# A change to a kernel

A Trainium2 kernel in raw Bass. Each change is traced through the code before it is run; then its result is given, and at the end why.

## The inputs

From the reference program:

~~~python
D_MODEL = 1024
BATCH = 1
SEQ = 256
DEPTH = 1
CTX_LEN = 256
GRID_W = 64
N_MIXERS = 2
EPS = 1e-6
N_MOD = 6
HG_EXPAND = 128
HG_HEADS = D_MODEL // HG_EXPAND
HG_DV = D_MODEL // HG_HEADS
HG_CHUNK = 64
N_HG_PROJ = 5
POOL_WINDOWS = (2, 4, 8, 16)
POOL_GROUPS = len(POOL_WINDOWS)
POOL_GDIM = D_MODEL // POOL_GROUPS
N_EXPERTS = 16
N_EXPERT_GROUPS = 4
EXPERTS_PER_GROUP = N_EXPERTS // N_EXPERT_GROUPS
TOP_K = 2
D_EXPERT = 256
DEPTH_2 = 4
CHUNK = 64
N_MIXERS_2 = 3
N_RET = (DEPTH_2 + 2) // 3
N_CONV = (DEPTH_2 + 1) // 3
N_SB = DEPTH_2 // 3
RET_HEADS = 4
RET_DK = D_MODEL // RET_HEADS
RET_DV = 2 * D_MODEL // RET_HEADS
ROPE_BASE = 10000.0
CONV_WIDTH = 31
SB_HEADS = 16
SB_DH = D_MODEL // SB_HEADS
SB_BLOCK = 128
D_FF = 4 * D_MODEL
_drawn_inputs = setup_inputs
def setup_inputs(seed=0):
    out = dict(first_inputs(seed))
    for name, value in second_inputs(seed + 1).items():
        if name != "x":
            out[name + "_2"] = value
    return out
def setup_inputs(seed=0):
    import zlib
    import numpy as np
    out = dict(_drawn_inputs(seed))
    spreads = {}
    factors = {'ctx': 3.501,
     'c_ctx': 4.236,
     'hg_lb_fwd': 2.786,
     'hg_lb_bwd': 2.729,
     'ret_q_norm_2': 3.88,
     'ret_k_norm_2': 3.925,
     'ret_gn_w_2': 4.004,
     'ret_gn_b_2': 7.964,
     'conv_pw1_b_2': 8.0,
     'conv_dw_b_2': 5.817,
     'conv_ln_w_2': 5.491,
     'conv_ln_b_2': 8.0,
     'conv_pw2_b_2': 7.091,
     'sb_q_norm_2': 8.0,
     'sb_k_norm_2': 26.847,
     'final_norm_2': 8.208}
    for name, (base, spread) in spreads.items():
        noise = np.random.default_rng([zlib.crc32(name.encode()), seed]).standard_normal(out[name].shape)
        drawn = base * np.exp(spread * noise) if base else spread * noise
        out[name] = __import__('jax').numpy.asarray(drawn.astype(out[name].dtype))
    for name, factor in factors.items():
        out[name] = (out[name] * factor).astype(out[name].dtype)
    return out
~~~

## The kernel

This version passes the check below. Parts that the changes do not touch are left out, as marked.

~~~python
from contextlib import ExitStack
import concourse.bass as bass
from concourse import mybir
F32 = mybir.dt.float32
F32R = mybir.dt.float32r
I32 = mybir.dt.int32
ALU = mybir.AluOpType
ACT = mybir.ActivationFunctionType
AX = mybir.AxisListType.X
MUL, ADD, SUB = ALU.mult, ALU.add, ALU.subtract
D = 1024
EPS = 1e-6
NEG = -1e30
NR, NS = 3, 4
# ... lines 15 to 30 left out
class Signal:
    def __init__(self, name, sem, table, counted):
        self.name, self.sem, self.table, self.n, self.counted = name, sem, table, 0, counted
# ... lines 34 to 37 left out
    def also(self, *event):
        if event:
            self.table[event] = self.n
    def at(self, *event):
        return self.sem, self.table[event] if self.counted else 1
    def last(self):
        return self.sem, self.n
class Landed:
    def __init__(self, sem):
        self.sem, self.n = sem, 0
    def __call__(self):
        self.n += 16
        return self.sem, 16
    def all(self, n):
        return self.sem, 16 * n
class Banks:
    def __init__(self, signals, place, freed):
        self.signals, self.place, self.freed = signals, place, freed
        self.turn, self.now = {}, {}
    def hold(self, pe, bank, *use):
        for name, value in self.freed.get(self.now.get(bank), ()):
            pe.wait_ge(self.signals[name].sem, value)
        self.now[bank] = use
        self.place[use] = bank
        return bank
    def next(self, pe, group, *use):
        k = self.turn.get(group, 0)
        self.turn[group] = k + 1
        return self.hold(pe, group[k % len(group)], *use)
    def of(self, *use):
        return self.place.get(use, 0)
    def free(self, use, *signals):
# ... lines 70 to 76 stand in the diff
    def plan(w, k0, nk, n0, nn):
        items.append((w[128 * k0:128 * (k0 + nk), n0:n0 + nn].rearrange("(k p) n -> p k n", p=128), nk, nn))
    def cols(w, n0, count):
        for j in range(count):
            plan(w, 0, 8, n0 + 256 * j, 256)
# ... lines 82 to 99 stand in the diff
        plan(wi, 4, 4, 1024 + 512 * c, 512)
    gate(0)
    gate(1)
# ... lines 103 to 151 left out
    for j in range(4):
        cols(I["sb_w_in_2"][0], 256 * j, 1)
        cols(I["sb_w_in_2"][0], 1024 + 256 * j, 1)
    rows(I["sb_w_out_2"][0], 8)
# ... lines 156 to 162 stand in the diff
        sb = lambda n, s, d=F32: ctx.enter_context(nc.sbuf_tensor(n, s, d))
        values = table.setdefault("values", {})
        signals = {}
        def signal(name):
            signals[name] = Signal(name, sem(name), values.setdefault(name, {}), "counted" in table)
            return signals[name]
        prj, trn, mm = signal("pe_project"), signal("pe_transpose"), signal("pe_product")
        whi_, ahi, aps, act = signal("act_weight_hi"), signal("act_hi"), signal("act_evacuate"), signal("act_other")
        wlv, vlo, vps, xr, vec = (signal("dve_weight_lo"), signal("dve_lo"), signal("dve_evacuate"),
                                  signal("dve_residual"), signal("dve_other"))
# ... lines 173 to 179 stand in the diff
        s_out = sem("out_landed")
        banks = Banks(signals, table.setdefault("place", {}), table.setdefault("freed", {}))
        bank = [ctx.enter_context(nc.psum_tensor(f"bank{i}", [128, 512], F32)) for i in range(8)]
        X = [sb(f"X{i}", [128, D])[:, :] for i in range(2)]
        raw = [sb(f"raw{i}", [128, 2048]) for i in range(NR)]
        whi = [sb(f"whi{i}", [128, 2048], F32R) for i in range(NS)]
        wlo = [sb(f"wlo{i}", [128, 2048], F32R) for i in range(NS)]
        HH, HL = sb("HH", [128, 4096], F32R), sb("HL", [128, 4096], F32R)
        YH, YL = sb("YH", [128, 2048], F32R), sb("YL", [128, 2048], F32R)
        CST = sb("CST", [128, C_END])
# ... lines 190 to 193 left out
        RBC = sb("RBC", [128, 256])
        MR = sb("MR", [4, 512])
        GI = sb("GI", [1, 8], I32)
        G1B, G2B = sb("G1B", [128, D]), sb("G2B", [128, D])
        ar = lambda o, n: ARENA[:, o:o + n]
        ident, ones, blk = CST[:, 0:128], CST[:, 128:256], CST[:, 256:384]
        f32 = lambda ap: ap.bitcast(F32)
# ... lines 201 to 209 stand in the diff
                turns = [NR, NR + 1] + turns
            if i == base["ret", 0]:
                turns = [t for t in turns if t < NR]
            turns.append(turns.pop(0))
            place.append(turns[-1])
# ... lines 215 to 228 stand in the diff
            r = 0
# ... lines 230 to 236 stand in the diff
        H8 = [eight(h[:, 0:2048]) for h in (HH, HL)]
        H16 = [eight(h[:, :]) for h in (HH, HL)]
        HX, HC = [h[:, :, 0:256] for h in H16], [h[:, :, 256:512] for h in H16]
        Y8 = [eight(h[:, :]) for h in (YH, YL)]
        eps = SM[:, 0:1]
# ... lines 242 to 255 stand in the diff
        rbc2 = twice(RBC[:, :])
        LB, LB1 = SM[:, 18:34], SM[:, 34:50]
        QO = eight(ar(0, 2048))
# ... lines 259 to 264 left out
        SC = [ar(12800 + 512 * i, 512) for i in range(2)]
        kd2 = two(ar(13824, 512))
# ... lines 267 to 272 stand in the diff
        HRS = SM[:, 50:54]
        PL = [ar(640 * i, 640) for i in range(2)]
# ... lines 275 to 355 left out
        def sync_program(sp):
            state, moe = {}, base["moe"]
            def load(i):
                if i >= len(items):
                    return
                src, nk, nn = items[i]
                if i == moe + 47:
                    sp.wait_ge(*vec.at("chosen"))
                    state["group"] = sp.value_load(GI[0:1, 0:1], min_val=0, max_val=3)
# ... lines 365 to 371 stand in the diff
            def load_mod(n):
                c, half = 4 + n // 2, n % 2
                if n >= 12:
# ... lines 375 to 386 stand in the diff
                src = I["w_mod"][0][512 * half:512 * half + 512, 512 * c:512 * c + 512]
                sp.dma_start(w.rearrange("p (k n) -> p k n", k=4), src.rearrange("(k p) n -> p k n", p=128)).then_inc(
# ... lines 389 to 413 stand in the diff
                    for n in range(12, 16):
                        load_mod(n)
                if i == moe + 15:
                    sp.wait_ge(*mm.at("mod_late", 11, 1))
                    sp.dma_start(FG, I["final_g"].rearrange("(o n) -> o n", o=1).to_broadcast([128, 1024])).then_inc(
                        *fgl())
                if i == moe + NR + 2:
                    sp.wait_ge(*xr.at("x", "hg", 0))
                    sp.dma_start(RW, I["router_w"].rearrange("(k p) e -> p k e", p=128)).then_inc(*router())
                    sp.dma_start(RB, I["router_b"].rearrange("(o e) -> o e", o=1).to_broadcast([128, 16])).then_inc(
                        *router())
                    sp.dma_start(G2B[:, :], bm[0:1, 5120:6144].to_broadcast([128, 1024])).then_inc(*gateb())
                    sp.dma_start(ar(8576, 776), I["consts"][:, C_MOE:C_MOE + 776]).then_inc(*router())
                for r in range(2):
                    if i == base["ret", r] + NR + 2:
                        quiet(BEFORE["ret", r])
                        sp.dma_start(ar(8192, 2048), I["consts"][:, C_RET:C_RET + 2048]).then_inc(*retc[r]())
                if i == base["conv"] + NR + 2:
                    quiet(BEFORE["conv"])
                    sp.dma_start(BO, I["conv_pw2_b_2"].to_broadcast([128, 1024])).then_inc(*convc())
                if i == base["sb"] + NR + 2:
                    quiet(BEFORE["sb"])
                    sp.dma_start(MSK, I["consts"][:, C_SB:C_SB + 384]).then_inc(*sbc())
                load(i)
            quiet(("ffn", 3))
            sp.dma_start(FN, I["final_norm_2"].rearrange("(o n) -> o n", o=1).to_broadcast([128, 1024])).then_inc(*finl())
            for i in range(2):
                sp.wait_ge(*vec.at("final", i))
                sp.dma_start(out[0, 128 * i:128 * i + 128, :], XN[i]).then_inc(s_out, 16)
            sp.wait_ge(s_out, 32)
        def tensor_program(pe):
            state = {"next": 0, "late": 0}
            def take():
# ... lines 447 to 457 stand in the diff
                return pe.matmul(ps, ll, rh, start=False, stop=stop)
            def proj_b(use, acts=None, n=256, ready=None, group=RING):
                a = acts or H8
                bs = [banks.next(pe, group, "b", use, m) for m in range(n // 256)]
                i, w = take()
                for k in range(8):
                    if ready is not None and k % 2 == 0:
                        pe.wait_ge(*(vlo, plo)[k // 2 % 2].at("n", ready, k // 2))
# ... lines 466 to 473 left out
                x.then_inc(*prj("item", i))
                prj.also("b", use)
            def proj_a(stage, acts, k0, begin, end):
# ... lines 477 to 489 left out
                x.then_inc(*prj("item", i))
# ... lines 491 to 494 left out
            def columns(k):
                src, n, off = pt[k]
                b = banks.next(pe, RING, "columns", k)
                pe.transpose(bank[b][:, 0:n], src[0:n, :], ident[0:n, 0:n]).then_inc(*trn("columns", k))
            def rms_rows(stage):
                banks.hold(pe, 0, "rms", stage)
                pe.wait_ge(*vec.at("rstd", stage))
                for i in range(2):
# ... lines 503 to 514 stand in the diff
                            x = pe.transpose(bank[b][:, 256 * m + 128 * i:256 * m + 128 * i + 128],
                                             xs[i][:, 128 * k:128 * k + 128], ident)
# ... lines 517 to 538 stand in the diff
                b = banks.next(pe, RING, "mod_cols", c)
                pe.wait_ge(*pmod.at("sums", c))
                if c // 2 in slot:
                    for k in range(4):
                        x = pe.matmul(bank[b][:, k:k + 1], acc[:, 128 * k:128 * k + 128], ones[:, 0:1], start=True, stop=True)
                else:
                    x = pe.matmul(bank[b][:, :], ones, acc, start=True, stop=True)
                x.then_inc(*trn("mod_cols", c))
            def unit_scores(u):
# ... lines 548 to 557 left out
                for h in range(2):
# ... lines 559 to 562 left out
                    x.then_inc(*trn("kdt", u, h))
# ... lines 564 to 613 left out
            def spread(p, b):
                banks.hold(pe, b, "hg_spread", p)
                pe.wait_ge(*vec.at("hg_scales", p))
                for h in range(2):
                    for t in range(2):
                        n = 2 * h + t
                        x = pe.matmul(bank[b][:, 128 * n:128 * n + 128], HRS[:, n:n + 1].to_broadcast([128, 128]), ident,
                                      start=True, stop=True)
                x.then_inc(*mm("hg_spread", p))
            def hgrn():
# ... lines 624 to 648 stand in the diff
                        for m in range(4):
                            if half == 0:
                                banks.hold(pe, m, "v", c, m)
                            for k in range(4):
                                q = 4 * half + k
                                cc = slice(128 * m, 128 * m + 128)
# ... lines 655 to 666 stand in the diff
                    p = READ_OUT.get(u)
                    unit_scores(u)
# ... lines 669 to 678 left out
                for j in range(4):
                    pe.wait_ge(*vlo.at("hg_y", j))
# ... lines 681 to 1052 left out
            ffn(2)
            ret(1)
            ffn(3)
# ... lines 1056 to 1078 stand in the diff
            def rstd(stage):
                ac.wait_ge(*vec.at("mean2", stage))
                ac.activation(ST[:, 12:14], ST[:, 10:12], ACT.Sqrt, bias=eps, scale=1.0 / D).then_inc(*act("rms", stage))
            def norm(stage, dst, shifted=False, late=False, ft=FT):
                if not late:
                    rstd(stage)
                for q in range(4):
                    ac.wait_ge(*(vec if shifted else vps).at("ft", stage, q))
                    ac.copy(dst[0][:, 2 * q:2 * q + 2, :], ft[:, 2 * q:2 * q + 2, :]).then_inc(*ahi("n", stage, q))
# ... lines 1088 to 1092 left out
            def unit_gate(u):
                p, d = u // 2, u % 2
                ac.wait_ge(*prj.at("b", ("z", u)))
                if u:
                    ac.wait_ge(*trn.at("kdt", u - 1, 1))
# ... lines 1098 to 1110 left out
            def unit_vec(u):
                d = u % 2
                last = 63 if d == 0 else 0
# ... lines 1114 to 1124 left out
            def products(n):
                ac.wait_ge(s_mod[n % 4], 16 * (n // 4 + 1))
                w = MRAW[n % 4].rearrange("p (k n) -> p k n", k=4)
                for k in range(4):
                    x = 4 * (n % 2) + k
                    ac.mul(w[:, k, :], w[:, k, :], cs[:, x, 0:1]).then_inc(*act("products", n))
            def hgrn():
                for k in range(1, 5):
                    load_rows(ac, k, rows)
                ac.wait_ge(*vps.at("columns", 0))
# ... lines 1135 to 1157 stand in the diff
                for j in range(4):
                    take()
                    ac.wait_ge(*prj.at("b", ("q", j)))
# ... lines 1161 to 1176 stand in the diff
                        banks.free(("v", c, m), aps)
                take()
# ... lines 1179 to 1181 left out
                def squares(p):
                    ac.wait_ge(*vps.at("hg_out", p))
                    ac.activation(HSQ, QO[:, 2 * p:2 * p + 2, :], ACT.Square).then_inc(*act("hg_sq", p))
# ... lines 1185 to 1192 left out
                def high(p):
                    s = slice(2 * p, 2 * p + 2)
                    ac.wait_ge(*vec.at("hg_y", p))
                    ac.copy(Y8[0][:, s, :], QO[:, s, :]).then_inc(*ahi("hg_y", p))
                for u in range(8):
                    p = READ_OUT.get(u)
                    ac.wait_ge(*trn.at("kdt", u, 0))
                    b = banks.of("kdt", u, 0)
                    ac.copy(KDT[:, 0, :, :], bank[b][:, :]).then_inc(*aps("kdt", u))
# ... lines 1202 to 1224 left out
            def moe():
                def mod_rows(c):
                    ac.wait_ge(*mm.at("mod_late", c, 1))
                    ac.copy((MR[:, :], G1B[0:4, 0:512])[c - 10], bank[(0, 2)[c - 10]][0:4, :]).then_inc(
                        *act("mod_rows", c))
                    banks.free(("mod_rows", c), act)
                def modulated(b, piece):
                    bk = banks.of("gather", b, piece)
                    ac.wait_ge(*mm.at("gather", b, piece))
                    if b:
                        ac.wait_ge(*vlo.at("h", b - 1, piece))
                    for k in range(4 * piece, 4 * piece + 4):
                        o = 128 * (k % 4)
                        ac.activation(FTB[:, 128 * k:128 * k + 128], bank[bk][:, o:o + 128], ACT.Identity,
                                      scale=MS[:, 16 + k:17 + k], bias=sh2[:, k:k + 1]).then_inc(*act("ftb", b, piece))
                    banks.free(("gather", b, piece), act)
# ... lines 1241 to 1251 left out
                def square(q):
# ... lines 1253 to 1258 left out
                    ac.copy(FT[:, 2 * q:2 * q + 2, :], bank[b][:, :]).then_inc(*aps("ft", "moe", q))
# ... lines 1260 to 1348 left out
                    ac.activation(SQ2[h8 % 2], bank[b][:, :], ACT.Square).then_inc(*aps("square", st, h8))
# ... lines 1350 to 1461 left out
                    ac.activation(SQ3[n % 2], bank[b][:, :], ACT.Square).then_inc(*aps("square", "sb", n))
# ... lines 1463 to 1522 left out
            ffn(3)
            rstd("final")
# ... lines 1525 to 1542 stand in the diff
            def columns(k):
                _, n, off = pt[k]
                b = banks.of("columns", k)
                ve.wait_ge(*trn.at("columns", k))
                ve.tensor_copy(PRM[:, off:off + n], bank[b][:, 0:n]).then_inc(*vps("columns", k))
                banks.free(("columns", k), vps)
            def rstd(stage, before, at=0):
                ve.wait_ge(*act.at("x2", before, at + 3))
                p = ST[:, at:at + 4].rearrange("p (i h) -> p i h", h=2)
                ve.tensor_tensor(ST[:, 10:12], p[:, :, 0], p[:, :, 1], ADD).then_inc(*vec("mean2", stage))
                ve.wait_ge(*act.at("rms", stage))
                ve.reciprocal(ST[:, 8:10], ST[:, 12:14]).then_inc(*vec("rstd", stage))
            def rms_rows(stage, before, at=0):
                rstd(stage, before, at)
                ve.wait_ge(*mm.at("rms", stage))
                ve.tensor_copy(RBC[:, :], bank[0][:, 0:256]).then_inc(*vps("rms", stage))
                banks.free(("rms", stage), vps)
                ve.wait_ge(*vps.last())
            def norm(stage, scale, shift, dst, before, at=0, late=False, ft_free=None):
                if not late:
                    rms_rows(stage, before, at)
                if ft_free == "moe":
                    ve.wait_ge(*ahi.at("h", 4, 1))
                elif ft_free is not None:
                    ve.wait_ge(*plo.at("n", ft_free, 3))
                def low_part(q):
                    kk = slice(2 * q, 2 * q + 2)
                    ve.wait_ge(*ahi.at("n", stage, q))
                    ve.tensor_tensor(dst[1][:, kk, :], FT[:, kk, :], f32(dst[0][:, kk, :]), SUB).then_inc(
                        *vlo("n", stage, q))
                for q in range(4):
                    b = banks.of("norm", stage, q)
                    ve.wait_ge(*trn.at("norm", stage, q))
                    for m in range(2):
                        k = 2 * q + m
                        src, sc = bank[b][:, 256 * m:256 * m + 256], scale[:, k:k + 1]
# ... lines 1579 to 1583 left out
                            x.then_inc(*vps("ft", stage, q))
# ... lines 1585 to 1612 left out
            def mod_cols(c):
                which, half = c // 2, c % 2
# ... lines 1615 to 1620 left out
                    ve.tensor_copy(TM, bank[b][:, 0:16]).then_inc(*vps("mod_cols", c))
# ... lines 1622 to 1627 left out
                    ve.tensor_tensor(o[:, :, 0], bank[b][:, 0:4], bb[:, :, 0], ADD).then_inc(*vps("mod_cols", c))
# ... lines 1629 to 1632 left out
                    ve.tensor_tensor(g, g, bank[b][:, :], ADD).then_inc(*vps("mod_cols", c))
                    banks.free(("mod_cols", c), vps)
            def unit_vec(u):
# ... lines 1636 to 1652 left out
                ref, last = (31, 63) if d == 0 else (32, 0)
# ... lines 1654 to 1672 left out
            def unit_scores(u):
# ... lines 1674 to 1682 left out
                ve.wait_ge(*trn.at("kdt", u, 1))
                ve.tensor_copy(KDT[:, 1, :, :], bank[b][:, :]).then_inc(*vps("kdt", u))
                banks.free(("kdt", u, 1), vps)
            def unit_state(u):
# ... lines 1687 to 1689 left out
                ve.wait_ge(*mm.at("state", u))
# ... lines 1691 to 1694 left out
                for n, c in enumerate(order):
                    for h in range(2):
                        b, o = (bs[2], 256 * h + 128 * (n // 2)) if c % 2 else (bs[h], 128 * (n + 1))
                        ve.wait_ge(vec.sem, vec.n - 1)
                        ve.scalar_tensor_tensor(SA[:, h, n + 1, :], SA[:, h, n, :],
                                                DEC[:, 8 * d + 4 * h + c:8 * d + 4 * h + c + 1], bank[b][:, o:o + 128],
                                                MUL, ADD).then_inc(*vec("state", u))
                for n in range(3):
                    banks.free(("state", u, n), vec)
            def hgrn():
                columns(0)
                ve.wait_ge(*act.at("cs"))
# ... lines 1707 to 1713 stand in the diff
                        ve.tensor_tensor(ft[:, 2 * q:2 * q + 2, :], two(bank[b][:, :]), rbc2, MUL).then_inc(
                            *vps("hat", stage, q))
# ... lines 1716 to 1721 stand in the diff
                def low_part(v, q):
                    stage, ft, dst = (("hg_x", FT, HX), ("hg_c", FTC, HC))[v]
                    kk = slice(2 * q, 2 * q + 2)
# ... lines 1725 to 1752 stand in the diff
                    mx, e0, e1 = SM[:, 50:58], SM[:, 58:66], SM[:, 66:74]
# ... lines 1754 to 1772 stand in the diff
                        ve.tensor_copy(VT[:, m, 512 * c:512 * c + 512], bank[m][:, :]).then_inc(*vps("v", c, m))
# ... lines 1774 to 1780 stand in the diff
                unit_vec(0)
                take()
                def mean(p):
                    b = banks.of("hg_sums", p)
# ... lines 1785 to 1787 left out
                def gated(p):
                    y = QO[:, 2 * p:2 * p + 2, :]
                    ve.wait_ge(*aps.at("g", p))
                    ve.scalar_tensor_tensor(y, y, prm("hg_gnorm", 0), two(HSG), MUL, MUL).then_inc(*vec("hg_gated", p))
# ... lines 1792 to 1794 left out
                def scaled(p):
# ... lines 1796 to 1800 left out
                    ve.wait_ge(*ahi.at("hg_y", p))
                    ve.tensor_tensor(Y8[1][:, y, :], QO[:, y, :], f32(Y8[0][:, y, :]), SUB).then_inc(*vlo("hg_y", p))
# ... lines 1803 to 1860 left out
                    ve.tensor_copy(FT[:, 2 * q:2 * q + 2, :], two(bank[b][:, :])).then_inc(*vps("ft", "moe", q))
# ... lines 1862 to 1934 left out
                ve.tensor_copy(CW[:, 0:4], bank[3][:, 0:4]).then_inc(*vps("weights"))
# ... lines 1936 to 1965 left out
                        ve.tensor_copy(CW[:, 4:20], bank[3][:, 260:276]).then_inc(*vps("weights"))
# ... lines 1967 to 2253 left out
            ve.wait_ge(*vec.last())
            ve.wait_ge(*finl.all(1))
            for i in range(2):
                ve.scalar_tensor_tensor(XN[i], X[i][:, :], ST[:, 8 + i:9 + i], FN, MUL, MUL).then_inc(*vec("final", i))
        def pool_program(po):
            def norm(stage, dst, ft=FT):
                for q in (1, 3):
                    kk = slice(2 * q, 2 * q + 2)
                    po.wait_ge(*ahi.at("n", stage, q))
                    po.tensor_tensor(dst[1][:, kk, :], ft[:, kk, :], f32(dst[0][:, kk, :]), SUB).then_inc(
                        *plo("n", stage, q))
            def own(ins):
                ins.then_inc(*pmod())
                po.wait_ge(*pmod.last())
            def row_sums(c):
                acc = MACC[c % 2]
                tiles = [MRAW[(2 * c - 8 + half) % 4] for half in range(2)]
                po.wait_ge(*act.at("products", 2 * c - 7))
# ... lines 2272 to 2274 left out
                if c >= 6:
                    po.wait_ge(*trn.at("mod_cols", c - 2))
                own(po.tensor_tensor(acc, tiles[0][:, 0:512], tiles[0][:, 512:1024], ADD))
# ... lines 2278 to 2284 stand in the diff
                norm(stage, H8)
        sync_program(nc.sync)
# ... lines 2287 to 2348 left out
~~~

## The check

Each version is built for the chip and then run in the instruction-level simulator with its race detector on. The run must end, and the outputs must be finite and agree with the reference within bounds. A version can fail by a data race, a semaphore race, a deadlock, NaN or inf, wrong values, a read of memory that it has not written, or a refusal by the build. The simulator fills memory that was never written with NaN and refuses most reads of bytes that still belong to an earlier tile. The race detector takes semaphore waits and drains, with what follows from them, as order. Queue order serves between TensorE's matmuls and transposes, except in the row-tile case below; on another engine it does not order a compute instruction's write after an earlier compute instruction's read, whatever the distance. It also counts as data races, when nothing orders them, two engines on one PSUM bank and 32-partition quadrant, reads included; two matmuls from different row tiles of one tiling mode into one bank and quadrant; and two Pool instructions in which different Q7 cores both read or both write the same 16 partitions, the cores being counted from each operand's start partition. A wait on an engine's compute instruction covers its earlier compute instructions. Most reads of SBUF or PSUM bytes last written under another tensor's name are refused, padding included.

## Change 1, to the kernel above

~~~diff
--- before.py
+++ after.py
@@ -70,7 +70,8 @@
         self.freed[use] = [(s.name, s.n) for s in signals]
 RING, SIDE = (4, 5, 6, 7), (1, 2, 3)
 OUT_GATE = (4, 6, 7, 7)
-MOD_SUMS = ((4,), (5,), (6,), (7,), (8, 9))
+MOD_FIRST = (0, 2, 1, 3)
+MOD_SUMS = ((4,), (5,), (6,), (7,), (8,), (9,))
 READ_OUT = {4: 0, 6: 1, 7: 2}
 def weights(I):
     items, base = [], {}
@@ -82,18 +83,11 @@
     def rows(w, nk, n0=0):
         for j in range(nk // 2):
             plan(w, 2 * j, 2, n0, 1024)
-    wm, wi = I["w_mod"][0], I["hg_w_in"][0]
-    whole = set()
-    def mod(c):
-        whole.update((len(items), len(items) + 1))
-        plan(wm, 0, 4, 512 * c, 512)
-        plan(wm, 4, 4, 512 * c, 512)
+    wi = I["hg_w_in"][0]
     def gate(u):
         cols(wi, 2048 + 1024 * (u % 2) + 256 * (u // 2), 1)
     def mark(name):
         base[name] = len(items)
-    for c in range(4):
-        mod(c)
     cols(wi, 0, 4)
     for c in range(2):
         plan(wi, 0, 4, 1024 + 512 * c, 512)
@@ -156,7 +150,7 @@
     ffn(2)
     ret(1)
     ffn(3)
-    return items, base, whole
+    return items, base
 def build(nc, I, out, table):
     with ExitStack() as ctx:
         sem = lambda n: ctx.enter_context(nc.semaphore(n))
@@ -173,7 +167,9 @@
         plo, pmod = signal("pool_lo"), signal("pool_modulation")
         s_mod = [sem(f"mod{i}_landed") for i in range(4)]
         s_ld = [sem(f"raw{i}_landed") for i in range(NR + 2)]
+        s_modf = [sem(f"mod_first{i}_landed") for i in range(4)]
         first, rows, xin, consts = (Landed(sem(n)) for n in ("first_landed", "rows_landed", "x_landed", "consts_landed"))
+        cin = Landed(sem("ctx_landed"))
         gateb, router, fgl = (Landed(sem(n)) for n in ("gate_landed", "router_landed", "final_g_landed"))
         retc = [Landed(sem(f"ret{i}_landed")) for i in range(2)]
         convc, sbc, finl = (Landed(sem(n)) for n in ("conv_landed", "sb_landed", "final_landed"))
@@ -201,9 +197,7 @@
         two = lambda ap: ap.rearrange("p (m n) -> p m n", m=2)
         eight = lambda ap: ap.rearrange("p (k n) -> p k n", k=8)
         twice = lambda ap: ap.rearrange("p (m n) -> p m n", m=1).to_broadcast([128, 2, 256])
-        items, base, whole = weights(I)
-        split_items = [i for i in range(len(items)) if i not in whole]
-        turn_of = {i: n for n, i in enumerate(split_items)}
+        items, base = weights(I)
         place, held, had, turns, newest = [], [], [], list(range(NR)), {}
         for i in range(len(items)):
             if i == base["moe"] + 7:
@@ -215,14 +209,6 @@
             held.append(newest.get(turns[-1]))
             newest[turns[-1]] = i
             had.append(place.count(turns[-1]))
-        due, n = [], NS - 1
-        for i in range(len(items)):
-            before = sum(1 for j in split_items[:n] if j < i)
-            due.append([])
-            while (n < len(split_items) and n < before + NS
-                   and all(w < i for w in whole if w <= split_items[n] - NR)):
-                due[i].append(n)
-                n += 1
         wlow = lambda i: wlv.at("w", i)
         col, pt, at = {}, [], 0
         for k, group in enumerate(PARAMS):
@@ -230,7 +216,7 @@
             for what, n in group:
                 col.setdefault(what, at + r)
                 r += n
-            pt.append((ar(5000 if k == 0 else 7000 + 128 * k, 128), r, at))
+            pt.append((ar(2048 + 128 * k, 128), r, at))
             at += r
         prm = lambda name, i, n=1: PRM[:, col[name] + i:col[name] + i + n]
         XC = [ar(12288 + 1024 * i, 1024) for i in range(2)]
@@ -242,14 +228,14 @@
         RW, RB, LT = ar(12544, 128), ar(12672, 16), SM[:, 176:192]
         XN = [ar(1024 * i, 1024) for i in range(2)]
         TMPA = [XN[1][:, 512 * i:512 * i + 512] for i in range(2)]
-        FT, FTC = eight(ar(2048, 2048)), eight(ar(8192, 2048))
+        FT, FTC = eight(ar(2048, 2048)), eight(ar(4096, 2048))
         ST = SM[:, 160:176]
         cs = SM[:, 2:18].rearrange("p (v k) -> p k v", v=2)
         CSv = CS[:, :].rearrange("p (k v) -> p k v", v=4)
         MODT = SM[:, 80:144].rearrange("p (v t) -> p v t", t=16)
         TM = SM[:, 208:224]
         slot = {0: 0, 1: 1, 3: 2, 4: 3}
-        MRS = [MR[:, :], ar(5400, 512)[0:4, :]]
+        MRS = [MR[:, :], G2B[0:4, 512:1024]]
         MS = SM[:, 224:256]
         sh1 = MODT[:, 0, :].rearrange("p (t v) -> p v t", v=2)
         sh2 = MODT[:, 2, :].rearrange("p (t v) -> p v t", v=2)[:, 0, :]
@@ -267,6 +253,8 @@
         DEC = SM[:, 144:160]
         HSQ, HSG = ar(9216, 512), ar(9728, 512)
         MRAW = [ar(o, 2048) for o in (10240, 6144, 8192, 12288)]
+        MFIRST = [r[:, :] for r in raw[0:3]] + [ar(o, 2048) for o in (0, 10240, 6144, 8192, 4096)]
+        HXX = ar(14336, 512)
         MACC = [ar(14336, 512), G2B[:, 0:512]]
         raw += [ar(12688, 2048), ar(5632, 2048)]
         MLATE = [ar(o, 2048) for o in (4352, 6400, 10240, 12688)]
@@ -365,7 +353,9 @@
                 if moe + 47 <= i < moe + 60 and i != moe + 49:
                     src = src(state["group"])
                 if held[i] is not None:
-                    sp.wait_ge(*(prj.at("item", held[i]) if held[i] in whole else wlow(held[i])))
+                    sp.wait_ge(*wlow(held[i]))
+                elif i < NR:
+                    sp.wait_ge(*prj.at("mod_rows", MOD_FIRST[i // 2]))
                 elif place[i] >= NR:
                     sp.wait_ge(*mm.at("mod_late", 11, 1))
                 sp.dma_start(raw[place[i]][:, :].rearrange("p (k n) -> p k n", k=nk), src).then_inc(s_ld[place[i]], 16)
@@ -375,12 +365,9 @@
                     sp.wait_ge(*mm.at("out", 7))
                 elif n >= 4:
                     sp.wait_ge(*pmod.at("tile", n - 4))
-                elif n == 1:
-                    sp.wait_ge(*vps.at("columns", 4))
-                elif n == 2:
-                    sp.wait_ge(*vlo.at("n", "hg_c", 2))
-                    sp.wait_ge(*plo.at("n", "hg_c", 3))
-                elif n == 3:
+                elif n < 3:
+                    sp.wait_ge(*prj.at("mod_rows", MOD_FIRST[2 + n // 2]))
+                else:
                     sp.wait_ge(*trn.at("norm", "hg_c", 3))
                     sp.wait_ge(*act.at("x2", "hg_c", 7))
                 w = MRAW[n % 4] if n < 12 else MLATE[n - 12]
@@ -389,25 +376,38 @@
                     s_mod[n % 4], 16)
             def quiet(stage):
                 sp.wait_ge(*xr.at("x", stage, 3))
+            def load_first(j):
+                for half in range(2):
+                    w = I["w_mod"][0][512 * half:512 * half + 512, 512 * MOD_FIRST[j]:512 * MOD_FIRST[j] + 512]
+                    sp.dma_start(MFIRST[2 * j + half].rearrange("p (k n) -> p k n", k=4),
+                                 w.rearrange("(k p) n -> p k n", p=128)).then_inc(s_modf[j], 16)
             sp.dma_start(CST[:, C_ID:C_ID + 128], I["consts"][:, C_ID:C_ID + 128]).then_inc(*first())
             load_rows(sp, 0, first)
-            for i in range(NR):
-                load(i)
+            load_first(0)
+            load_first(1)
             for i in range(2):
                 sp.dma_start(X[i], I["x"][0, 128 * i:128 * i + 128, :]).then_inc(*xin())
+            load_first(2)
+            load_first(3)
+            load(0)
             for i in range(2):
-                sp.dma_start(XC[i], I["ctx"][0, 128 * i:128 * i + 128, :]).then_inc(*xin())
-            for i in range(NR, 13):
-                load(i)
+                sp.dma_start(XC[i], I["ctx"][0, 128 * i:128 * i + 128, :]).then_inc(*cin())
+            load(1)
             load_mod(0)
             load_mod(1)
+            load(2)
+            load_mod(2)
+            load(3)
+            load_mod(3)
+            for i in range(4, 6):
+                load(i)
             sp.dma_start(CST[:, 128:], I["consts"][:, 128:C_END]).then_inc(*consts())
             bm = I["b_mod"]
             sp.dma_start(G1B[:, :], bm[0:1, 2048:3072].to_broadcast([128, 1024])).then_inc(*gateb())
             sp.dma_start(LT, I["consts"][:, C_LT:C_LT + 16]).then_inc(*router())
-            for i in range(13, len(items)):
-                if i == 14 or 16 <= i < 20:
-                    n = 2 if i == 14 else 2 * i - 28
+            for i in range(6, len(items)):
+                if 6 <= i < 10:
+                    n = 2 * i - 8
                     load_mod(n)
                     load_mod(n + 1)
                 if i == moe + 2:
@@ -447,11 +447,8 @@
                 i = state["next"]
                 state["next"] += 1
                 nk = items[i][1]
-                if i in whole:
-                    pe.wait_ge(s_ld[place[i]], 16 * had[i])
-                    return i, [raw[place[i]][:, :].rearrange("p (k n) -> p k n", k=nk)]
                 pe.wait_ge(*wlow(i))
-                return i, [w[turn_of[i] % NS][:, :].rearrange("p (k n) -> p k n", k=nk) for w in (whi, wlo)]
+                return i, [w[i % NS][:, :].rearrange("p (k n) -> p k n", k=nk) for w in (whi, wlo)]
             def mm3(ps, lh, ll, rh, rl, start, stop):
                 pe.matmul(ps, lh, rh, start=start, stop=False)
                 pe.matmul(ps, lh, rl, start=False, stop=False)
@@ -503,12 +500,15 @@
                     x = pe.matmul(bank[0][:, 128 * i:128 * i + 128], ST[:, 8 + i:9 + i].to_broadcast([128, 128]), ident,
                                   start=True, stop=True)
                 x.then_inc(*mm("rms", stage))
-            def norm(stage, xs, before=None, late=False):
+            def norm(stage, xs, before=None, late=False, apart=()):
                 for q in range(4):
                     if before is not None:
                         pe.wait_ge(*xr.at("x", before, q // 2))
                         pe.wait_ge(*xr.at("x", before, 2 + q // 2))
-                    b = banks.next(pe, RING, "norm", stage, q)
+                    if q < len(apart):
+                        b = banks.hold(pe, apart[q], "norm", stage, q)
+                    else:
+                        b = banks.next(pe, RING, "norm", stage, q)
                     for m in range(2):
                         for i in range(2):
                             k = 2 * q + m
@@ -517,22 +517,22 @@
                     x.then_inc(*trn("norm", stage, q))
                 if not late:
                     rms_rows(stage)
-            def mod_rows(c):
+            def mod_rows(j):
+                c = MOD_FIRST[j]
                 b = banks.next(pe, SIDE, "mod_rows", c)
-                if c == 0:
+                if j == 0:
                     pe.wait_ge(*vec.at("cs"))
-                for half in range(2):
-                    i, (w,) = take()
-                    for k in range(4):
-                        x = pe.matmul(bank[b][0:4, :], f32(CSv[:, 4 * half + k, :]), w[:, k, :], start=half == 0 and k == 0,
-                                      stop=half == 1 and k == 3)
-                    x.then_inc(*prj("item", i))
-                prj.also("mod_rows", c)
-            def mod_cols(c):
+                pe.wait_ge(s_modf[j], 32)
+                for k in range(8):
+                    w = MFIRST[2 * j + k // 4][:, 512 * (k % 4):512 * (k % 4) + 512]
+                    x = pe.matmul(bank[b][0:4, :], f32(CSv[:, k, :]), w, start=k == 0, stop=k == 7)
+                x.then_inc(*prj("mod_rows", c))
+            def mod_cols(j):
+                c = MOD_FIRST[j]
                 b = banks.next(pe, SIDE, "mod_cols", c)
                 pe.wait_ge(*act.at("mod_rows", c))
                 for k in range(4):
-                    x = pe.transpose(bank[b][:, 4 * k:4 * k + 4], MRS[c % 2][:, 128 * k:128 * k + 128], ident[0:4, 0:4])
+                    x = pe.transpose(bank[b][:, 4 * k:4 * k + 4], MRS[j % 2][:, 128 * k:128 * k + 128], ident[0:4, 0:4])
                 x.then_inc(*trn("mod_cols", c))
             def mod_sums(c):
                 acc = MACC[c % 2]
@@ -624,25 +624,28 @@
                 pe.wait_ge(*first.all(9))
                 columns(0)
                 mod_rows(0)
-                pe.wait_ge(*xin.all(4))
-                norm("hg_x", X, late=True)
-                rms_rows("hg_x")
-                mod_rows(1)
-                mod_cols(0)
-                norm("hg_c", XC, late=True)
-                rms_rows("hg_c")
-                mod_rows(2)
-                mod_cols(1)
                 pe.wait_ge(*rows.all(16))
                 for k in range(1, 5):
                     columns(k)
+                mod_rows(1)
+                pe.wait_ge(*xin.all(2))
+                norm("hg_x", X, late=True)
+                mod_cols(0)
+                mod_cols(1)
+                mod_rows(2)
+                rms_rows("hg_x")
                 mod_rows(3)
                 mod_cols(2)
                 mod_cols(3)
                 for j in range(4):
                     proj_b(("q", j), H16, 256, "hg_x" if j == 0 else None)
-                pe.wait_ge(*vlo.at("n", "hg_c", 2))
-                pe.wait_ge(*plo.at("n", "hg_c", 3))
+                    if j == 0:
+                        pe.wait_ge(*cin.all(2))
+                        norm("hg_c", XC, late=True, apart=SIDE)
+                        rms_rows("hg_c")
+                for n in MOD_SUMS[0]:
+                    mod_sums(n)
+                pe.wait_ge(*vlo.at("n", "hg_c", 3))
                 for c in range(2):
                     for half in range(2):
                         i, w = take()
@@ -655,12 +658,12 @@
                                 x = mm3(bank[m][:, :], H16[0][:, q, cc], H16[1][:, q, cc], w[0][:, k, :], w[1][:, k, :],
                                         q == 0, q == 7)
                         x.then_inc(*prj("item", i))
-                        for n in MOD_SUMS[2 * c + half]:
+                        for n in MOD_SUMS[2 * c + half + 1]:
                             mod_sums(n)
                     prj.also("v", c)
                 pe.wait_ge(*consts.all(1))
                 proj_b(("z", 0), H16, 512)
-                for n in MOD_SUMS[4]:
+                for n in MOD_SUMS[5]:
                     mod_sums(n)
                 proj_b(("z", 1), H16, 512)
                 for u in range(8):
@@ -1056,23 +1059,21 @@
             assert state["next"] == len(items)
         def scalar_program(ac):
             state = {"next": 0}
-            def split(n):
-                if n >= len(split_items):
+            def split(i):
+                if i >= len(items):
                     return
-                i = split_items[n]
                 ac.wait_ge(s_ld[place[i]], 16 * had[i])
-                if n >= NS:
-                    ac.wait_ge(*prj.at("item", split_items[n - NS]))
-                ac.copy(whi[n % NS][:, :], raw[place[i]][:, :]).then_inc(*whi_("w", i))
+                if i >= NS:
+                    ac.wait_ge(*prj.at("item", i - NS))
+                ac.copy(whi[i % NS][:, :], raw[place[i]][:, :]).then_inc(*whi_("w", i))
             def take(count=1):
                 for _ in range(count):
-                    i = state["next"]
                     state["next"] += 1
-                    for n in due[i]:
-                        split(n)
+                    split(state["next"] + NS - 2)
             def square_half(x, n, stage=None):
                 ac.wait_ge(*act.last())
-                ac.activation(XN[0][:, 0:512], x, ACT.Square, accum_out=ST[:, n:n + 1]).then_inc(*act("x2", stage, n))
+                square = HXX if stage in ("hg_x", "hg_c") else XN[0][:, 0:512]
+                ac.activation(square, x, ACT.Square, accum_out=ST[:, n:n + 1]).then_inc(*act("x2", stage, n))
             def sum_squares(xs, stage, at=0):
                 for q in range(4):
                     square_half(xs[q // 2][:, 512 * (q % 2):512 * (q % 2) + 512], at + q, stage)
@@ -1135,23 +1136,34 @@
                 ac.activation(SM[:, 2:18], prm("c", 0, 16), ACT.Silu).then_inc(*act("silu"))
                 ac.wait_ge(*act.last())
                 ac.copy(CSv[:, :, 0:2], cs).then_inc(*act("cs"))
-                ac.wait_ge(*xin.all(4))
+                def mod_out(j):
+                    c = MOD_FIRST[j]
+                    ac.wait_ge(*prj.at("mod_rows", c))
+                    if j >= 2:
+                        ac.wait_ge(*trn.at("mod_cols", MOD_FIRST[j - 2]))
+                    b = banks.of("mod_rows", c)
+                    ac.copy(MRS[j % 2], bank[b][0:4, :]).then_inc(*act("mod_rows", c))
+                    banks.free(("mod_rows", c), act)
+                def normed(q):
+                    ac.wait_ge(*vec.at("ft", "hg_x", q))
+                    ac.copy(HX[0][:, 2 * q:2 * q + 2, :], FT[:, 2 * q:2 * q + 2, :]).then_inc(*ahi("n", "hg_x", q))
+                mod_out(0)
+                ac.wait_ge(*xin.all(2))
                 sum_squares(X, "hg_x")
                 rstd("hg_x")
+                mod_out(1)
+                mod_out(2)
+                normed(0)
+                normed(1)
+                split(0)
+                ac.wait_ge(*cin.all(2))
                 sum_squares(XC, "hg_c", 4)
-                rstd("hg_c")
-                for c in range(4):
-                    take(2)
-                    ac.wait_ge(*prj.at("mod_rows", c))
-                    if c >= 2:
-                        ac.wait_ge(*trn.at("mod_cols", c - 2))
-                    b = banks.of("mod_rows", c)
-                    ac.copy(MRS[c % 2], bank[b][0:4, :]).then_inc(*act("mod_rows", c))
-                    banks.free(("mod_rows", c), act)
-                split(0)
-                norm("hg_x", HX, shifted=True, late=True)
+                mod_out(3)
+                normed(2)
+                normed(3)
                 split(1)
                 split(2)
+                rstd("hg_c")
                 for d in range(2):
                     ac.wait_ge(*vec.at("lb_max", d))
                     ac.activation(SM[:, 58:74], SM[:, 58:74], ACT.Exp).then_inc(*act("lb", d))
@@ -1161,16 +1173,18 @@
                     b = banks.of("b", ("q", j), 0)
                     ac.activation(QO[:, 2 * j:2 * j + 2, :], bank[b][:, :], ACT.Silu).then_inc(*aps("q", j))
                     banks.free(("b", ("q", j), 0), aps)
-                    if j == 0:
+                    if j == 2:
                         norm("hg_c", HC, shifted=True, late=True, ft=FTC)
-                    if j >= 2:
-                        products(2 * j - 4)
-                        products(2 * j - 3)
+                    if j != 2:
+                        n = (0, 1, 1, 2)[j]
+                        products(2 * n)
+                        products(2 * n + 1)
                 for c in range(2):
                     for half in range(2):
                         take()
-                        products(4 + 4 * c + 2 * half)
-                        products(5 + 4 * c + 2 * half)
+                        if 2 * c + half < 3:
+                            products(6 + 4 * c + 2 * half)
+                            products(7 + 4 * c + 2 * half)
                     ac.wait_ge(*prj.at("v", c))
                     for m in (1, 3):
                         ac.copy(VT[:, m, 512 * c:512 * c + 512], bank[m][:, :]).then_inc(*aps("v", c, m))
@@ -1525,18 +1539,15 @@
             assert state["next"] == len(items)
         def vector_program(ve):
             state = {"next": 0}
-            def split(n):
-                if n < len(split_items):
-                    i = split_items[n]
+            def split(i):
+                if i < len(items):
                     ve.wait_ge(*whi_.at("w", i))
-                    ve.tensor_tensor(wlo[n % NS][:, :], raw[place[i]][:, :], f32(whi[n % NS][:, :]), SUB).then_inc(
+                    ve.tensor_tensor(wlo[i % NS][:, :], raw[place[i]][:, :], f32(whi[i % NS][:, :]), SUB).then_inc(
                         *wlv("w", i))
             def take(count=1):
                 for _ in range(count):
-                    i = state["next"]
                     state["next"] += 1
-                    for n in due[i]:
-                        split(n)
+                    split(state["next"] + NS - 2)
             def own(ins):
                 ins.then_inc(*vec())
                 ve.wait_ge(*vec.last())
@@ -1707,7 +1718,6 @@
                 ve.tensor_tensor(CSv[:, :, 2:4], cs, f32(CSv[:, :, 0:2]), SUB).then_inc(*vec("cs"))
                 def normalized(v):
                     stage, ft = (("hg_x", FT), ("hg_c", FTC))[v]
-                    rms_rows(stage, stage, 4 * v)
                     for q in range(4):
                         b = banks.of("norm", stage, q)
                         ve.wait_ge(*trn.at("norm", stage, q))
@@ -1716,6 +1726,7 @@
                         banks.free(("norm", stage, q), vps)
                 def modulated(v, q):
                     stage, ft = (("hg_x", FT), ("hg_c", FTC))[v]
+                    ve.wait_ge(*vps.at("hat", stage, q))
                     for k in (2 * q, 2 * q + 1):
                         ve.tensor_scalar(ft[:, k, :], ft[:, k, :], MS[:, 8 * v + k:8 * v + k + 1], sh1[:, v, k:k + 1], MUL,
                                          ADD).then_inc(*vec("ft", stage, q))
@@ -1725,28 +1736,33 @@
                     ve.wait_ge(*ahi.at("n", stage, q))
                     ve.tensor_tensor(dst[1][:, kk, :], ft[:, kk, :], f32(dst[0][:, kk, :]), SUB).then_inc(
                         *vlo("n", stage, q))
-                take(8)
-                normalized(0)
-                normalized(1)
-                mod_cols(0)
-                mod_cols(1)
+                def scales_of(half):
+                    for v in range(2):
+                        o = 8 * v + 4 * half
+                        sc = MODT[:, 1, :].rearrange("p (t v) -> p v t", v=2)[:, v, 4 * half:4 * half + 4]
+                        own(ve.scalar_tensor_tensor(MS[:, o:o + 4], sc, 1.0, prm("norm1_g", 4 * half, 4), ADD, MUL))
                 for k in range(1, 5):
                     columns(k)
+                rstd("hg_x", "hg_x")
+                mod_cols(0)
                 mod_cols(2)
-                mod_cols(3)
-                for v in range(2):
-                    sc = MODT[:, 1, :].rearrange("p (t v) -> p v t", v=2)[:, v, :]
-                    own(ve.scalar_tensor_tensor(MS[:, 8 * v:8 * v + 8], sc, 1.0, prm("norm1_g", 0, 8), ADD, MUL))
+                scales_of(0)
+                ve.wait_ge(*mm.at("rms", "hg_x"))
+                ve.tensor_copy(RBC[:, :], bank[0][:, 0:256]).then_inc(*vps("rms", "hg_x"))
+                banks.free(("rms", "hg_x"), vps)
+                ve.wait_ge(*vps.last())
+                normalized(0)
                 modulated(0, 0)
                 modulated(0, 1)
                 split(0)
                 low_part(0, 0)
+                mod_cols(1)
+                mod_cols(3)
+                scales_of(1)
                 modulated(0, 2)
                 modulated(0, 3)
                 low_part(0, 2)
                 split(1)
-                for q in range(4):
-                    modulated(1, q)
                 split(2)
                 for d, name in enumerate(("hg_lb_fwd", "hg_lb_bwd")):
                     a0, a1 = prm(name, 0, 8), prm(name, 8, 8)
@@ -1754,19 +1770,31 @@
                     own(ve.tensor_tensor(mx, a0, a1, ALU.max))
                     ve.tensor_tensor(e0, a0, mx, SUB).then_inc(*vec())
                     ve.tensor_tensor(e1, a1, mx, SUB).then_inc(*vec("lb_max", d))
+                    if d == 0:
+                        rstd("hg_c", "hg_c", 4)
                     ve.wait_ge(*act.at("lb", d))
                     own(ve.tensor_tensor(mx, e0, e1, ADD))
                     own(ve.reciprocal(mx, mx))
                     own(ve.tensor_tensor(LB[:, 8 * d:8 * d + 8], e0, mx, MUL))
                     own(ve.tensor_tensor(LB1[:, 8 * d:8 * d + 8], e1, mx, MUL))
                 take()
-                low_part(1, 0)
-                low_part(1, 2)
-                take(3)
+                ve.wait_ge(*mm.at("rms", "hg_c"))
+                ve.tensor_copy(RBC[:, :], bank[0][:, 0:256]).then_inc(*vps("rms", "hg_c"))
+                banks.free(("rms", "hg_c"), vps)
+                ve.wait_ge(*vps.last())
+                normalized(1)
+                for q in range(4):
+                    modulated(1, q)
+                take(2)
+                for q in range(4):
+                    low_part(1, q)
+                take()
+                for n in MOD_SUMS[0]:
+                    mod_cols(n)
                 for c in range(2):
                     for half in range(2):
                         take()
-                        for n in MOD_SUMS[2 * c + half]:
+                        for n in MOD_SUMS[2 * c + half + 1]:
                             mod_cols(n)
                     ve.wait_ge(*prj.at("v", c))
                     for m in (0, 2):
@@ -1774,7 +1802,7 @@
                         banks.free(("v", c, m), vps)
                 take()
                 ve.wait_ge(*consts.all(1))
-                for n in MOD_SUMS[4]:
+                for n in MOD_SUMS[5]:
                     mod_cols(n)
                 for d in range(2):
                     own(ve.memset(SC[d], 0.0))
@@ -2278,7 +2306,6 @@
                 pmod.also("tile", 2 * c - 8)
                 pmod.also("sums", c)
             norm("hg_x", HX)
-            norm("hg_c", HC, FTC)
             for c in range(4, 10):
                 row_sums(c)
             for stage in (("ret", 0), ("ffn", 0), "conv", ("ffn", 1), "sb", ("ffn", 2), ("ret", 1), ("ffn", 3)):
~~~

### Trace

1. Hunks in order.
 - Constants: `MOD_FIRST=(0,2,1,3)`; `MOD_SUMS` has six entries.
 - `weights`: the eight whole `w_mod` items go, with `whole`, `split_items`, `turn_of` and `due`.
 - Semaphores: `s_modf[4]` and `cin`.
 - Arena: `pt` at 2048+128k, `FTC` at 4096, `MRS[1]=G2B[0:4,512:1024]`, `MFIRST`, `HXX` at 14336.
 - SP: guards for raw 0..2 and `load_mod` 0..3, `load_first`, new issue order.
 - PE: `take`, `norm(apart=SIDE)`, `mod_rows`, `mod_cols`, order of `hgrn`.
 - ACT: `split`, `HXX`, `mod_out`, `normed`, `products` moved.
 - DVE: `rstd` and the RBC copy apart, `scales_of`, four `low_part(1,q)`. Pool: `norm("hg_c")` gone.

2. Arena spans: QO 0-2048, FT 2048-4096, FTC 4096-6144, MRAW 10240/6144/8192/12288 (2048 each), XC 12288-14336, HXX and MACC[0] 14336-14848. MFIRST 3..7 are 0, 10240, 6144, 8192, 4096, which serve j=1 (second half), j=2 (10240, 6144) and j=3 (8192, 4096). None meets XC, HXX or the rows in 2048-2688.

3. Who overwrites MFIRST? `load(0)` and `load(1)` wait `prj.at("mod_rows", MOD_FIRST[0])`, `load(2)` waits MOD_FIRST[1]: raw0, raw1 and raw2 match j=0,0,1. `load_mod(0)` and `(1)` wait MOD_FIRST[2]; `load_mod(2)` waits MOD_FIRST[3]. Each matches its region. QO over region 0 follows `prj.at("b",("q",j))`, later on PE than mod_rows(1). FTC over 4096 follows `trn.at("norm","hg_c",q)`, later than mod_rows(3). `load_mod(3)` over XC waits both the transposes and ACT's squares, `x2 ... 7`. Closed.

4. Are the `pt` rows safe from FT? PE transposes columns 0..4 before norm hg_x, and DVE writes FT after `trn.at("norm","hg_x",q)`. Both DMA groups were waited on by PE (`first.all(9)`, `rows.all(16)`). Safe.

5. HXX against MACC[0]: Pool's row_sums(4) waits `products` 1, issued on ACT after both square sets, and `square_half` waits `act.last()` before each square. MRS[1] and MACC[1] are disjoint columns of G2B. `mod_out(2)` waits trn mod_cols 0 before rewriting MR; `mod_out(3)` waits trn mod_cols 2 before rewriting G2B. Both match j-2.

6. Semaphores: each `s_modf[j]` gets two DMAs and is waited at 32, the full total. `xin` carries two DMAs and is waited at 32; `cin` likewise. The Trainium skill's DMA page says only the full increment means landed; these are full totals. `s_ld` has one load in flight per raw buffer: load(3) waits `wlow(0)`, which DVE gives only after ACT's copy of item 0.

7. SIDE banks by hand: mod_rows j0→1, j1→2; mod_cols j0→3, j1→1; mod_rows j2→2, j3→3; mod_cols j2→1, j3→2. mod_rows(2) needs `mod_out(1)`, which ACT reaches after squares and `rstd("hg_x")`. That needs DVE's `mean2`, reached after columns 1..4, all issued earlier on PE. mod_rows(3) needs DVE's mod_cols(0), already possible. The order has no cycle here. norm hg_c holds 1, 2, 3 with the current uses mod_cols 1, mod_cols 3 and mod_rows 3, then a RING bank. `banks.of` finds each by `place`. The v products hold 0..3 after DVE's RBC copy frees 0 and normalized(1) frees 1, 2, 3.

8. RING turns: columns 4,5,6,7,4; norm hg_x 5,6,7,4; q0 5; norm hg_c q3 6; q1 7, q2 4, q3 5; mod_sums 4..8 on 6,7,4,5,6; z0 7,4; mod_sums 9 on 5. Each predecessor has a consumer earlier than the need: q0's norm bank 5 is freed by normalized(0), and mod_sums(6) on bank 4 needs q2's silu.

9. Does a cycle form around hg_c? PE stops in `rms_rows("hg_c")` for DVE's reciprocal. DVE gives lb_max 0, then waits x2 7, writes mean2 and waits act rms. ACT has done splits 0..2, then `rstd("hg_c")`, then waits lb_max 0. Items 1 and 2 need only mod_rows and earlier waits. `mod_out(3)` waits prj mod_rows 3, which PE issues before its mod_cols(3) wait. DVE waits for mod_cols 1 and 3 only after modulated(0,0..1) and split(0), which ACT's normed(0..1) and split(0) match. No cycle.

10. Later supply. load(4) follows load_mod(3), which needs norm hg_c q3, issued before q1. ACT split(4) at j=1 waits item 0; split(5) at j=2 waits item 1; split(6) at j=3 waits item 2. load(6) needs pmod tiles 0 and 1, from products 0 and 1 at j=0. load(7) needs row_sums(5), products 3 at j=1. load(8) needs row_sums(6): products 5 at j=3 and trn mod_cols 4, now issued before v. load(9) needs row_sums(7): products 7 in the first v trip and trn mod_cols 5. Products run 0-1, 2-3, 4-5, 6-7, 8-9, 10-11: all twelve. DVE drains mod_cols 4..9 in PE's order.

11. Split buffers: removing eight items shifts the index by 8, and 8%4=0, so slots are the former ones. `whi[i%NS]` waits `prj item i-NS`; PE had waited wlow, so DVE's read is covered too. Takes before z are four for q and four for v on both engines.

12. DVE's own hazards. Is RBC overwritten for hg_c while hg_x multiplies still read it? Queue order does not cover that, but `ve.wait_ge(*vps.at("hat", stage, q))` was added and modulated(0,3) covers the last read. It also orders the in-place update after its producer. ST[8:10] is rewritten only after DVE waited mm rms hg_x. ST[10:12] is rewritten after act rms hg_x, and ACT rewrites ST[12:14] after mean2 hg_c, later than the reciprocal that read it.

13. Scales: chunks 0 and 2 give shift and scale for k 0..3, so `scales_of(0)` and modulated(0,0..1) have their inputs; chunks 1 and 3 come before `scales_of(1)`. The `own` waits order MS and the earlier MODT writes. The body of mod_cols is left out. PRM: trn mod_cols 0 follows norm q3, for which PE waited the copy of columns 4.

14. Low parts: Pool gives hg_x 1 and 3, DVE 0 and 2, matching proj_b's alternation. For hg_c DVE gives all four, and PE waits `vlo ... 3`. That implies ahi 3, hence all reads of FTC are over before `prj v`, whatever VT's place (left out).

15. `ones` in mod_sums comes from the consts DMA, while PE waits consts only after v. The version before also ran mod_sums(4) earlier than that wait. Anything that orders it lies in row_sums or mod_cols lines left out; the printed `pmod.at("sums", c)` is still waited first. The new SP order issues consts after load(5), which depends on nothing in row_sums, so a Pool wait there cannot deadlock. This stays a residual uncertainty.

16. Weighing: no fault follows from the printed lines. The riskiest new access is the reuse of RBC and of the 4096 region, closed by the `hat` wait and by `trn.at("norm","hg_c",q)` behind mod_rows(3). Left-out waits on consts or on removed events are the remaining risk. The forecast is a pass.

Verdict before the run: it passes the check (chance of passing: 80 in 100).

### Result

The version failed with a data race.

~~~text
RaceCondition: Single-core race (core 0)
READ(CST) without proper synchronization with prior op WRITE(CST) that updates consts_landed to 16, but this READ only waited on consts_landed >= 0. The prior op is SDMA packets on HWDGE queue of SP (qSPDynamicHW) engines 0,1,2,3,4,5,6,7,8,9,10,11,12,13,14,15 (#31 on engine 0).
Prior Instruction I-91 :  SP DMACopy out=[dt.float32@CST_set+128:[[1792, 128], [1, 1664]]] in=[dt.float32@in_consts_set+128:[[5016, 128], [1, 1664]]] queue=qSPDynamicHW mode=Copy oob_is_err=True cce_op=AluOpType.bypass single_packet=False ant_dge_precooked=True  update:S[consts_landed]+=16
Current Instruction I-1087 :  PE Matmult wait:S[pool_modulation]>=3 out=[dt.float32@bank6_set:[[512, 128], [1, 512]]] in=[dt.float32@ARENA_set+14336:[[14848, 128], [1, 512]], dt.float32@CST_set+128:[[1792, 128], [1, 128]]] start_tensor_calc=True stop_tensor_calc=True tile_size=(128, 128) tile_position=(0, 0)  update:S[pe_transpose]++1
~~~

## Trying a fix

Step 15 left this open. I-1087 is the `mod_sums(4)` matmul on bank 6. It waits for `pool_modulation` 3 and reads `ones`, CST columns 128 to 255, which I-91 writes. PE waits for `consts_landed` only before z0. Before the change, ACT's take for q2 likely waited for item 13, loaded behind the constants, ahead of products 0, so `pmod.at("sums", 4)` carried that order. Now products 0 and 1 follow `split(3)`, and item 3 is loaded before the constants. The added `for n in MOD_SUMS[0]:` runs straight after q3, with nothing ordering the DMA. A repair must put PE's `consts.all(1)` before the first sum. Moving the existing wait there also covers sums 5 to 9; waiting in Pool would cover the read only indirectly.

~~~diff
--- before.py
+++ after.py
@@ -644,4 +644,5 @@
                         norm("hg_c", XC, late=True, apart=SIDE)
                         rms_rows("hg_c")
+                pe.wait_ge(*consts.all(1))
                 for n in MOD_SUMS[0]:
                     mod_sums(n)
@@ -662,5 +663,4 @@
                             mod_sums(n)
                     prj.also("v", c)
-                pe.wait_ge(*consts.all(1))
                 proj_b(("z", 0), H16, 512)
                 for n in MOD_SUMS[5]:
~~~

The wait for 16 now precedes every read of `ones`, and queue order keeps it ahead of z0. It cannot deadlock: SP issues the constants after load(5), which needs wlow(2), the hg_c transposes and ACT's squares, all reachable before the first sum. The main risk is a second lost order, above all the G1B load behind DVE's `mod_cols(4)`, whose wait would stand in left-out lines. A pass is still the likelier outcome. Chance of passing: 74 in 100.

The patched version passed the check.

The run confirms that the moved wait closes the reported race and that no further fault appears in the simulator; the patched version was not run on a chip. It cures the fault without an extra wait. "A repair must put PE's `consts.all(1)` before the first sum" is too strong: a wait in Pool ahead of its signal for sum 4 would also order the read, since PE waits for that signal. "likely waited for item 13" needed no hedge: the printed `due` loop gives it. The order of the G1B load stays a guess at left-out lines.

## Why change 1 failed

The rule is in the message and on the Trainium skill's DMA page: a DMA's data has landed only at its full increment, and a reader needs a wait that implies that count. Before the change no printed wait on the constants preceded the first sums. They were protected by the full count of a later load on the same queue, because a semaphore write lands only after the earlier writes of its engine. A chip could multiply by `ones` that has not landed, so the harm is real though dependent on timing (not run).

The trace in hindsight. Step 15 went wrong. It found the exact read and the late wait, then said "Anything that orders it lies in row_sums or mod_cols lines left out" and left it as residual.

The old order was printed. SP issued consts before `for i in range(13, len(items))`. ACT ran `products(2 * j - 4)` only from j=2, after a `take()` whose `due` list, by count, split item 13. Both DMAs span 128 partitions and so use 16 engines, so item 13's full count covered consts, through products, Pool and PE.

The change removed this twice over: products 0 and 1 moved to j=0 behind `split(3)`, and consts moved behind `load(5)`, with `load(6)` the first item after it. Step 10 listed these very trips without comparing them with the consts DMA. Step 16's claim that no fault follows from the printed lines fell with step 15. Step 11 reached a true result by a wrong reason: the old slots were `turn_of[i] % NS`, which already left out the eight whole items, so the slot index never shifted and 8%4=0 plays no part. The patched version keeps the new order of products and loads, so neither move had to be taken back.

To carry over. When a change moves work earlier or reorders DMA issues, find for each read of loaded data that comes before any explicit wait for it which later DMA's full count used to imply its landing. Then recount whether the new chain still includes a DMA issued after it on the same queue that posts its increment on every engine it uses; if not, give the read a wait that implies the load's own full count.
